# A change to a kernel

A Trainium2 kernel in raw Bass. Each change is traced through the code before it is run; then its result is given, and at the end why.

## The inputs

From the reference program:

~~~python
D_MODEL = 2048
BATCH = 1
SEQ = 256
DEPTH = 1
N_META = 16
BLOCK_Q = 128
ROPE_THETA = 500000.0
EPS = 1e-6
N_DIFF_HEADS = 8
DIFF_HEAD_DIM = 64
DIFF_V_DIM = 2 * DIFF_HEAD_DIM
DIFF_ROT_DIM = DIFF_HEAD_DIM // 4
N_FOX_HEADS = 8
FOX_HEAD_DIM = 128
N_BRANCH = 2
DIFF_QK_W = N_DIFF_HEADS * 2 * DIFF_HEAD_DIM
DIFF_V_W = N_DIFF_HEADS * DIFF_V_DIM
FOX_W = N_FOX_HEADS * FOX_HEAD_DIM
W_IN_SPLITS = (DIFF_QK_W, DIFF_QK_W, DIFF_V_W, FOX_W, FOX_W, FOX_W, N_FOX_HEADS, D_MODEL, D_MODEL)
W_IN_COLS = sum(W_IN_SPLITS)
PEER_HEADS = 8
PEER_N_KEYS = 128
PEER_N_EXPERTS = PEER_N_KEYS * PEER_N_KEYS
PEER_KEY_DIM = 128
PEER_HALF = PEER_KEY_DIM // 2
PEER_TOPK = 16
PEER_CHUNK = 128
kernel_name = 'hybrid_diff_fox_peer_meta'
_drawn_inputs = setup_inputs
def setup_inputs(seed: int = 0) -> dict:
    key = jax.random.key(seed)
    ks = jax.random.split(key, 24)
    f32 = jnp.float32
    nrm = lambda k, shape, sc: jax.random.normal(k, shape, f32) * sc
    L_ = DEPTH
    return {
        'x': nrm(ks[0], (BATCH, SEQ, D_MODEL), 1.0),
        'meta_tokens': nrm(ks[1], (N_META, D_MODEL), 1.0),
        'norm_mix_g': 1.0 + nrm(ks[2], (L_, D_MODEL), 0.02),
        'w_in': nrm(ks[3], (L_, D_MODEL, W_IN_COLS), D_MODEL ** -0.5),
        'b_forget': 2.0 + nrm(ks[4], (L_, N_FOX_HEADS), 0.5),
        'b_gate': nrm(ks[5], (L_, N_BRANCH, D_MODEL), 0.02),
        'diff_q_norm_g': 1.0 + nrm(ks[6], (L_, DIFF_HEAD_DIM), 0.02),
        'diff_k_norm_g': 1.0 + nrm(ks[7], (L_, DIFF_HEAD_DIM), 0.02),
        'fox_q_norm_g': 1.0 + nrm(ks[8], (L_, FOX_HEAD_DIM), 0.02),
        'fox_k_norm_g': 1.0 + nrm(ks[9], (L_, FOX_HEAD_DIM), 0.02),
        'lambda_q1': nrm(ks[10], (L_, DIFF_HEAD_DIM), 0.1),
        'lambda_k1': nrm(ks[11], (L_, DIFF_HEAD_DIM), 0.1),
        'lambda_q2': nrm(ks[12], (L_, DIFF_HEAD_DIM), 0.1),
        'lambda_k2': nrm(ks[13], (L_, DIFF_HEAD_DIM), 0.1),
        'diff_subln_g': 1.0 + nrm(ks[14], (L_, DIFF_V_DIM), 0.02),
        'w_branch_diff': nrm(ks[15], (L_, DIFF_V_W, D_MODEL), DIFF_V_W ** -0.5),
        'w_branch_fox': nrm(ks[16], (L_, FOX_W, D_MODEL), FOX_W ** -0.5),
        'w_out': nrm(ks[17], (L_, D_MODEL, D_MODEL), D_MODEL ** -0.5),
        'norm_peer_g': 1.0 + nrm(ks[18], (L_, D_MODEL), 0.02),
        'peer_w_query': nrm(ks[19], (L_, D_MODEL, PEER_HEADS * PEER_KEY_DIM), D_MODEL ** -0.5),
        'peer_sub_keys': nrm(ks[20], (L_, PEER_HEADS, 2, PEER_N_KEYS, PEER_HALF), PEER_HALF ** -0.5),
        'peer_expert_u': nrm(ks[21], (L_, PEER_N_EXPERTS, D_MODEL), D_MODEL ** -0.5),
        'peer_expert_v': nrm(ks[22], (L_, PEER_N_EXPERTS, D_MODEL), PEER_HEADS ** -0.5),
    }
def setup_inputs(seed=0):
    import zlib
    import numpy as np
    out = dict(_drawn_inputs(seed))
    spreads = {}
    factors = {'b_gate': 5.61,
     'diff_q_norm_g': 3.004,
     'diff_k_norm_g': 3.153,
     'fox_q_norm_g': 17.527,
     'fox_k_norm_g': 18.597,
     'lambda_q1': 6.328,
     'diff_subln_g': 9.302,
     'norm_peer_g': 11.389}
    for name, (base, spread) in spreads.items():
        noise = np.random.default_rng([zlib.crc32(name.encode()), seed]).standard_normal(out[name].shape)
        drawn = base * np.exp(spread * noise) if base else spread * noise
        out[name] = __import__('jax').numpy.asarray(drawn.astype(out[name].dtype))
    for name, factor in factors.items():
        out[name] = (out[name] * factor).astype(out[name].dtype)
    return out
~~~

## The kernel

This version passes the check below. Parts that the changes do not touch are left out, as marked.

~~~python
import numpy as np
from contextlib import ExitStack
import concourse.bass as bass
from concourse import mybir
F32 = mybir.dt.float32
F32R = mybir.dt.float32r
U32 = mybir.dt.uint32
BF16 = mybir.dt.bfloat16
ACT = mybir.ActivationFunctionType
ALU = mybir.AluOpType
AX = mybir.AxisListType
ds = bass.ds
P = 128
D = 2048
KC = D // P
META = 16
T = 256
L = META + T
HEADS = 8
PER_HEAD = 10
NK = 128
TOPK = 16
# ... lines 23 to 29 left out
LAM_INIT = 0.2
HALF = 1024
# ... lines 32 to 35 left out
F_BRANCH = B_W_IN
F_OUT = F_BRANCH + B_BRANCH
F_QUERY = F_OUT + B_OUT
F_U = F_QUERY + B_QUERY
F_V = F_U + B_U
BLOCKS = F_V + B_V
PIECES = [(0, 2), (2, 4), (4, 8), (8, 12), (12, 16)]
STARTS = {a: n for n, (a, b) in enumerate(PIECES)}
QK_AT = {"dq": (0, T), "dk": (T, L), "fq": (T + L, T), "fk": (2 * T + L, L)}
QK_W = 2 * (T + L)
PAIRS = (0, 2, 6, 7, 8, 9)
# ... lines 47 to 52 stand in the diff
FIRST_CONSTS = P + 1
PARAMS = [("g_mix", KC), ("g_peer", KC), ("b_gate", 2 * KC), ("g_dq", 1), ("g_dk", 1), ("g_fq", 1), ("g_fk", 1),
          ("g_sub", 1), ("b_forget", 1), ("lambdas", 256), ("w_forget", KC * HEADS), ("sub_keys", HEADS * NK)]
def columns(table):
    at, out = 0, {}
# ... lines 58 to 62 left out
    at, width = columns(CONSTS)
# ... lines 64 to 92 left out
def spread(ap, dim, n):
    shape = list(ap.shape)
    shape[dim] = n
    return ap.broadcast_to(shape)
class Chain:
    def __init__(self, eng, sem):
        self.eng, self.sem, self.base, self.n = eng, sem, 0, 0
    def link(self, ins, before_max=False):
        self.n += 1
        ins.then_inc(self.sem, 1)
        self.eng.wait_ge(self.sem, self.base + self.n)
        if before_max:
            self.stand(self.n)
# ... lines 106 to 113 stand in the diff
        self.base, self.n = self.start + turns * self.per_turn, 0
def hybrid_layer(nc, stream, u_cols, u_rows, v_rows, x_t, params, consts, h1_rows, gates_at, cum_at, out):
    with ExitStack() as ctx:
        def sb(name, cols, dt=F32):
            return ctx.enter_context(nc.sbuf_tensor(name, [P, cols], dt))
        def sem(name):
            return ctx.enter_context(nc.semaphore(name))
# ... lines 121 to 123 left out
        whi = sb("whi", 4 * HALF, F32R)
        wlo = sb("wlo", 2 * HALF, F32R)
        small = sb("small", 1472)
        psum = ctx.enter_context(nc.psum_tensor("psum", [P, 8 * 512], F32))
        def bank(b, a=0, w=512):
            return psum[:, b * 512 + a:b * 512 + a + w]
# ... lines 130 to 132 left out
            def take(self, w):
                a = self.a
                self.a += w
                assert self.a <= self.b, (self.a, self.b)
                return arena[:, a:a + w]
            def again(self):
                return Region(self.first, self.b)
# ... lines 140 to 147 left out
        xT = low.take(KC * L).rearrange("p (k t) -> p k t", k=KC)
        r_gates = low.sub(2 * KC * T)
        p_sb = low.take(p_w)
        scal = low.take(16)
# ... lines 152 to 155 left out
        c_sb = high.take(c_w)
        C = {n: c_sb[:, a:a + w] for n, (a, w) in c_at.items()}
        C.update({n: p_sb[:, a:a + w] for n, (a, w) in p_at.items()})
        wf = C["w_forget"].rearrange("p (k h) -> p k h", k=KC)
        neg_lam = scal[:, 0:1]
# ... lines 161 to 172 stand in the diff
        qk_std = w1.take(QK_W)
        qk = w1.take(QK_W)
        assert w1.a <= r_work.a + KC * L
        w1.a = w0.a
# ... lines 177 to 180 left out
        vT = [w1.take(L), small[:, T:T + L]]
# ... lines 182 to 205 left out
        best, index, gate_exp = (late.take(TOPK) for n in range(3))
# ... lines 207 to 238 left out
        xhi, xlo = (xr[:, n * KC * L:(n + 1) * KC * L].rearrange("p (k t) -> p k t", k=KC) for n in range(2))
# ... lines 240 to 284 left out
        def f(ap):
            return ap.bitcast(F32)
# ... lines 287 to 289 left out
        bank_free = sem("bank_free")
        low_copied, low_added = sem("x_lo_half_copied"), sem("x_lo_half_added")
        loaded, x_loaded = sem("constants_loaded"), [sem(f"x_loaded{n}") for n in range(4)]
# ... lines 293 to 298 stand in the diff
        forget_abs, cum_done, cum_stored, cum_moved, lam_dots, lam_exp = (
            sem("forget_abs"), sem("cum_done"), sem("cum_stored"), sem("cum_moved"), sem("lambda_dots"),
            sem("lambda_exp"))
# ... lines 302 to 306 left out
        pt_done, pt_ready, pv_done, o_ready = sem("p_transposed"), sem("p_ready"), sem("pv_done"), sem("heads_out")
        sig_done, key_scores, scores_sb = sem("sigmoids"), sem("head_key_scores"), sem("head_scores_in_sbuf")
# ... lines 309 to 311 left out
        padding_set = sem("padding_set")
# ... lines 313 to 332 left out
        def hi_half(act, base, k):
            s = k % 4
            act.wait_ge(landed[s], base * 4 + 16 * (k // 4 + 1))
            nc.scalar.activation(whi[:, s * HALF:(s + 1) * HALF], raw[:, s * HALF:(s + 1) * HALF],
                                 ACT.Copy).then_inc(hi_done, 1)
        def lo_half(dve, base, k):
            s = k % 4
            dve.wait_ge(hi_done, base + k + 1)
            nc.vector.tensor_tensor(wlo[:, k % 2 * HALF:(k % 2 + 1) * HALF], raw[:, s * HALF:(s + 1) * HALF],
                                    f(whi[:, s * HALF:(s + 1) * HALF]), ALU.subtract).then_inc(lo_done, 1)
# ... lines 343 to 349 left out
        def lo_block(dve, b):
# ... lines 351 to 354 left out
            if split:
                for z in range(2):
                    if z:
                        dve.wait_ge(hi_done, 2 * F_U + 2 * b + 2)
                    nc.vector.tensor_tensor(lows[b % 2][:, z], *(t[:, z] for t in halves), ALU.subtract).then_inc(lo_done, 1)
            else:
# ... lines 361 to 379 stand in the diff
                    sp.wait_ge(lo_done, i * 4 + (s + 1))
                    load(i * 4 + (4 + s), s)
            def load_block(b):
                sp.dma_start(slots[b % 3], u_blocks[b] if b < B_U else v_blocks[b - B_U]).then_inc(block_landed[b % 3], 16)
# ... lines 384 to 386 left out
            def move_picks(h):
                sp.wait_ge(picked[1], h + 1)
                if h > 1:
                    sp.wait_ge(moved[h % 2], 64 * (h // 2))
# ... lines 391 to 429 left out
        def _(pe):
# ... lines 431 to 459 left out
            def pair_block(base, k, b_free, b, both, hi, split=None):
                pe.wait_ge(bank_free, b_free)
                first, second = {}, {}
                if split is not None:
                    first, second = ({a - c: split + n + 1 for n, (a, _) in enumerate(PIECES) if c <= a < c + 8}
                                     for c in (0, 8))
                pair_half(base, k, b, both[0:8], hi[0:8], True, False, first)
                pair_half(base, k + 1, b, both[8:16], hi[8:16], False, True, second)
            def mul_block(base, k, b_free, acc, hi, lo, split=None):
                pe.wait_ge(bank_free, b_free)
                first, second = {}, {}
                if split is not None:
                    first, second = ({a - c: split + n + 1 for n, (a, b) in enumerate(PIECES) if c <= a < c + 8}
# ... lines 473 to 514 stand in the diff
                        pe.wait_ge(roped, i + 1)
                        for n, keys in enumerate(KEYS):
                            for c, b in enumerate((3, 6)):
# ... lines 518 to 547 left out
                    if p in (8, 9):
                        j = p - 8
                        pe.wait_ge(pt_ready, i * 2 + j + 1)
                        pe.wait_ge(o_ready, i * 2 + j + 1)
                        pe.wait_ge(v_ready, i * 2 + j + 1)
                        if j:
                            mm(bank(7, 0, T), C["mean128"], o_sq, start=True, stop=True).then_inc(o_ms, 1)
                        mm(bank(2, j * T, T), v[j][:, 0:P], pT[j][:, 0:T], start=True, stop=False)
                        mm(bank(2, j * T + P - META, META + P), v[j][:, P:2 * P], pT[j][:, T:T + META + P],
# ... lines 557 to 562 stand in the diff
                base = i * 4 + 2 * F_BRANCH
                pair_half(base, 2 * q, 2 + q % 2, both[0:8], hi[0:8], True, True, split[0])
                pair_half(base, 2 * q + 1, q % 2, both[8:16], hi[8:16], True, True, split[1])
# ... lines 566 to 682 left out
            def last_value_block(c):
# ... lines 684 to 692 left out
                for n in range(4):
                    last = mm(psum[0:TS, (4 + n) * 512:(5 + n) * 512], Whi[q][:, P:TD], lo_w[n], start=False, stop=True,
                              skip_group_check=True)
                    if n % 2:
                        last.then_inc(low_products, 1)
                for n in range(4):
# ... lines 699 to 701 left out
                    mm(bank(n), Whi[q][:, 0:P], lo_w[n], start=False, stop=True,
                       skip_group_check=True).then_inc(last_products, 1)
            last_value_block(B_V - 1)
        @block.scalar
        def _(act):
# ... lines 707 to 741 stand in the diff
                        hi_half(act, i * 20, 2 * p + 4)
                        A(sm[:, 18:19], C["eps"], ACT.Sqrt)
                    act.wait_ge(half_done, i * 20 + 2 * p + 2)
# ... lines 745 to 773 stand in the diff
                            last = A(rope_a[a:a + 32, :], qk[b:b + 32, 0:T + L], ACT.Copy)
                        last.then_inc(rot_done, 1)
                    if p in (2, 4):
                        q, k = (("dq", "dk"), ("fq", "fk"))[p // 2 - 1]
# ... lines 778 to 781 left out
                        A(qk_std[:, at:at + n], bank(3 if p == 2 else 4, 0, L), ACT.Sqrt,
                          bias=eps).then_inc(head_std, 1)
                    if p in (5, 6):
# ... lines 785 to 788 left out
                        for c in ((0, 1), (2,))[j]:
                            act.wait_ge(masked, i * 3 + c + 1)
                            for n, keys in enumerate(KEYS):
                                s = prob[c][:, n * KEYS[0]:n * KEYS[0] + keys]
                                last = A(s, s, ACT.Exp, scale=-1.0, bias=neg_max[:, 2 * c + n:2 * c + n + 1],
                                         accum_out=zsum[:, 2 * c + n:2 * c + n + 1])
                            last.then_inc(exped, 1)
                    if p in (8, 9):
                        j = p - 8
                        act.wait_ge(pv_done, i * 2 + j + 1)
                        if j == 0:
# ... lines 800 to 805 stand in the diff
                    act.wait_ge(heads_normed, HEADS)
# ... lines 807 to 815 stand in the diff
                A(br[j], bank(2 * (1 - j) + q, T, T), ACT.Copy).then_inc(low_copied, 1)
            def branch_hi(i, m):
# ... lines 818 to 823 stand in the diff
                    sigmoids(i, q)
                    branch_hi(i, 2 * q)
                    branch_hi(i, 2 * q + 1)
# ... lines 827 to 838 left out
            with act.Fori(0, B_OUT // 2) as i:
                for q in range(2):
                    for j in range(2):
                        act.wait_ge(half_done, i * 4 + (2 * F_OUT + 2 * q + j + 1))
                        if j:
                            act.wait_ge(bank_free, i * 2 + (F_OUT + q + 3))
                            A(h2_sq[:, ds(i * 2 + q, 1), :], h1T[:, ds(i * 2 + q, 1), :], ACT.Square
                              ).then_inc(sq_done, 1)
                        hi_half(act, i * 4 + 2 * F_OUT, 2 * q + 4 + j)
            act.wait_ge(ms_done, 2)
            A(rstd2, bank(7, 0, T), ACT.Sqrt, bias=eps).then_inc(std_done, 1)
            act.wait_ge(rows_ps, 1)
            A(rows[:, D + HALF:2 * D], bank(0, 0, HALF), ACT.Copy).then_inc(rows_act, 1)
            for a, b in PIECES:
                act.wait_ge(normed, KC + b)
                A(zhi[:, a:b], h2[:, a:b, :].rearrange("p k (g t) -> p k g t", t=TS), ACT.Copy).then_inc(split_hi, 1)
            act.wait_ge(rows_ps, 3)
            A(rows[:, 0:D], bank(2, 0, D), ACT.Copy)
            A(rows[:, D:D + HALF], bank(6, 0, HALF), ACT.Copy).then_inc(rows_act, 1)
            act.wait_ge(rows_act, 2)
            act.dma_start(h1_rows, rows).then_inc(rows_out, 16)
            act.wait_ge(normed, 2 * KC)
            A(x_twice, spread(h2[:, :, TD:T].unsqueeze(2), 2, 2), ACT.Copy).then_inc(x_doubled, 1)
            def head_scores(h):
                act.wait_ge(key_scores, h + 1)
                if h == 0:
                    act.wait_ge(split_lo, 20)
                if h == 3:
# ... lines 867 to 870 left out
            def route_scores(t):
                act.wait_ge(scores_sb, t // 2 + 1)
                act.wait_ge(sc_taken, t + 1)
                A(sc, st[:, t // 2, 1 - t % 2, :, :], ACT.Copy).then_inc(sc_ready, 1)
# ... lines 875 to 932 left out
            for j in range(2):
                act.wait_ge(low_products, j + 1)
                A(low_rows[0:TS, j * HALF:(j + 1) * HALF], psum[TS:P, 2048 + j * HALF:2048 + (j + 1) * HALF],
                  ACT.Copy).then_inc(low_sb, 1)
            for n in range(4):
                act.wait_ge(last_products, n + 1)
                A(arena[:, n * 512:(n + 1) * 512], bank(n), ACT.Copy).then_inc(out_sb, 1)
                if n % 2:
                    act.wait_ge(res_sb, n // 2 + 1)
                    act.dma_start(out[P:TD, n // 2 * HALF:(n // 2 + 1) * HALF],
# ... lines 943 to 948 stand in the diff
            pool.dma_start(cum_at, fg[2][0:HEADS, :]).then_inc(cum_stored, 16)
            pool.wait_ge(cum_stored, 16)
            pool.dma_start(cum_keys, cum_at.rearrange("h t -> (h t)").unsqueeze(0).broadcast_to([P, HEADS * L])
# ... lines 952 to 971 left out
            for h in range(HEADS):
                pool.wait_ge(o_ready, 2 * h + 1)
                pool.dma_start(blank[:, h * width:(h + 1) * width].rearrange("p (a n) -> p a n", n=P),
                               spread(zeros.unsqueeze(1), 1, width // P)).then_inc(zeroed, 16)
                if h == 0:
# ... lines 977 to 982 stand in the diff
                s = row_buffer(n)
                if n >= RING:
                    pool.wait_ge(row_used, n - (RING if n <= ROWS else 2) + 1)
# ... lines 986 to 989 left out
            def scatter(b, at, gate):
                pool.indirect_dma_start(every, bass.IndirectOffsetOnAxis(at.bitcast(U32), 0), gate, None,
                                        compute_op=ALU.add).then_inc(scattered[b], 16)
# ... lines 993 to 1024 left out
            for n in range(ROWS, 2 * ROWS):
                gather(n)
        @block.vector
# ... lines 1028 to 1082 stand in the diff
                                                  qk_std[:, at:at + n], ALU.mult, ALU.mult)
                def mask_max(c, b, mask):
                    for n, keys in enumerate(KEYS):
                        a = n * KEYS[0]
                        last = V.tensor_tensor_reduce(out=prob[c][:, a:a + keys], in0=bank(b, a, keys),
                                                      in1=mask[:, a:a + keys], scale=-1.0, scalar=3e38,
# ... lines 1089 to 1107 stand in the diff
                        if (p, j) == (3, 1):
                            normed_piece("dq")
                            normed_piece("dk").then_inc(head_normed, 1)
                        if (p, j) == (4, 1):
# ... lines 1112 to 1115 left out
                            V.tensor_tensor(qk[:, 0:T + L], rope_b, rope_a, ALU.add).then_inc(roped, 1)
# ... lines 1117 to 1155 left out
                            V.scalar_tensor_tensor(o, o, C["g_sub"], o_std, ALU.mult, ALU.mult
                                                   ).then_inc(heads_normed, 1)
                        if (p, j) in ((7, 1), (8, 1)):
# ... lines 1159 to 1161 left out
                            V.tensor_copy(pT[c][:, 0:T], bank(b, 0, T))
                            V.tensor_copy(pT[c][:, T + META:T + META + P], bank(b, T, P))
                            V.tensor_copy(pT[c][0:META, T:T + META], psum[0:META, b * 512 + 4 * P - META:b * 512 + 4 * P])
# ... lines 1165 to 1170 stand in the diff
                dve.wait_ge(split_hi, count + n + 1)
                V.tensor_tensor(ylo[:, a:b, :], src, f(yhi[:, a:b, :]), ALU.subtract).then_inc(split_lo, 1)
            dve.wait_ge(heads_normed, HEADS)
            for n, (a, b) in enumerate(PIECES):
                piece_lo(oT[:, a % HEADS:a % HEADS + b - a, 0 if a >= HEADS else 1, :], n, 5)
            def merge_product(i, q, j):
                dve.wait_ge(half_done, i * 4 + (2 * F_BRANCH + 2 * q + j + 1))
                if j == 0:
                    lo_half(dve, i * 4 + 2 * F_BRANCH, 2 * q + 2)
                    dve.wait_ge(sig_done, i * 2 + q + 1)
# ... lines 1181 to 1389 left out
    dq, dk, dv, fq, fk, fv, wf, ga, gb = (w_in[:, a:b] for a, b in zip(cuts[:-1], cuts[1:]))
# ... lines 1391 to 1393 left out
    dq, dk = (w.reshape(D, HEADS, P)[:, :, turned].reshape(D, n) for w in (dq, dk))
# ... lines 1395 to 1400 left out
    first = cols.reshape(KC, P, F_U, P).transpose(2, 1, 0, 3).reshape(F_U, P, D)
# ... lines 1402 to 1405 left out
    for at, part in ((0, first), (F_U, u[0:2])):
# ... lines 1407 to 1409 left out
    x_t = np.ascontiguousarray(tokens.T.reshape(KC, P, L).transpose(1, 0, 2).reshape(P, KC * L))
    at, width = columns(PARAMS)
    params = np.zeros((P, width), np.float32)
# ... lines 1413 to 1418 left out
    put("g_dq", np.tile(inputs["diff_q_norm_g"][0][half], 2)[:, None])
# ... lines 1420 to 1437 left out
    gates_at = nc.dram_tensor("gates", (P, NK, TD), F32, kind="Internal").ap()
# ... lines 1439 to 1443 left out
~~~

## The check

Each version is built for the chip and then run in the instruction-level simulator with its race detector on. The run must end, and the outputs must be finite and agree with the reference within bounds. A version can fail by a data race, a semaphore race, a deadlock, NaN or inf, wrong values, a read of memory that it has not written, or a refusal by the build. The simulator fills memory that was never written with NaN and refuses most reads of bytes that still belong to an earlier tile. The race detector takes semaphore waits and drains, with what follows from them, as order. Queue order serves between TensorE's matmuls and transposes, except in the row-tile case below; on another engine it does not order a compute instruction's write after an earlier compute instruction's read, whatever the distance. It also counts as data races, when nothing orders them, two engines on one PSUM bank and 32-partition quadrant, reads included; two matmuls from different row tiles of one tiling mode into one bank and quadrant; and two Pool instructions in which different Q7 cores both read or both write the same 16 partitions, the cores being counted from each operand's start partition. A wait on an engine's compute instruction covers its earlier compute instructions. Most reads of SBUF or PSUM bytes last written under another tensor's name are refused, padding included.

## Change 1, to the kernel above

~~~diff
--- before.py
+++ after.py
@@ -47,6 +47,7 @@
 KEYS = (META + P, META + 2 * P)
 SC_W = sum(KEYS)
 PT_W = 2 * P + META + P + META
+WF_LO, WF_W = 32, 32 + HEADS
 CONSTS = [("mean2048", P), ("eps", 1), ("rope_cos", T + L), ("rope_sin", T + L), ("mask", SC_W), ("mean64", P),
           ("mean128", P), ("ident", P), ("one", 1),
           ("iota16", TOPK), ("token", 2), ("coef", 4)]
@@ -106,8 +107,8 @@
     def stand(self, n):
         n %= 32
         self.eng.memset(self.spare[:, n:n + 1], 0.0)
-    def enter(self, i, per_turn):
-        self.start = self.base + self.n
+    def enter(self, i, per_turn, first=0):
+        self.start = self.base + self.n - first * per_turn
         self.base, self.n, self.per_turn = self.start + i * per_turn, 0, per_turn
     def leave(self, turns):
         assert self.n == self.per_turn, (self.n, self.per_turn)
@@ -161,12 +162,14 @@
         gates = r_gates.again().take(2 * KC * T).rearrange("p (g t) -> p g t", g=2 * KC)
         oT = r_o.again().take(2 * HEADS * T).rearrange("p (h j t) -> p h j t", h=HEADS, j=2)
         w0 = r_work.again()
-        hn = w0.take(KC * L).rearrange("p (k t) -> p k t", k=KC)
+        w0.take(KC * L)
         rstd0 = w0.take(L)
         fg = [w0.take(L) for _ in range(4)]
         lam_t = w0.take(64)
-        sums = [small[:, n * L:(n + 1) * L] for n in range(4)]
-        wf_hi, wf_lo = (whi[:, 3 * HALF + n * P:3 * HALF + (n + 1) * P] for n in range(2))
+        x_sq = r_gates.again().take(KC * L).rearrange("p (n k t) -> p n k t", n=4, k=KC // 4)
+        wf_all = whi[:, HALF:HALF + WF_W * KC].rearrange("p (k c) -> p k c", c=WF_W)
+        wf_hi, wf_pad, wf_lo = wf_all[:, :, 0:HEADS], wf_all[:, :, HEADS:WF_LO], wf_all[:, :, WF_LO:WF_W]
+        factor, factor_q = rstd0[:, 0:L], rstd0[:, META:L]
         w1 = r_work.again()
         qk_raw = w1.take(QK_W)
         qk_sq = w1.take(QK_W)
@@ -293,6 +296,8 @@
         first_loaded, params_loaded, sums_done = sem("first_constants_loaded"), sem("params_loaded"), sem("sums_done")
         wf_split, wf_rest = sem("forget_weights_hi"), sem("forget_weights_lo")
         sq_done, ms_done, std_done = sem("squares_done"), sem("mean_square_done"), sem("std_done")
+        g_loaded, squared, gates_scaled, forget_low = (
+            sem("norm_weights_loaded"), sem("head_squares"), sem("gates_scaled"), sem("forget_low_rows"))
         h2_weighted, h1_summed = sem("h2_weighted"), sem("h1_squares_summed")
         normed, split_hi, split_lo = sem("normed"), sem("x_hi_done"), sem("x_lo_done")
         forget_ps, forget_z, forget_e = sem("forget_logits"), sem("forget_z"), sem("forget_ln")
@@ -361,19 +366,23 @@
                 nc.vector.tensor_tensor(lows[b % 2], *halves, ALU.subtract).then_inc(lo_done, 2)
         @block.sync
         def _(sp):
-            for k in range(0, KC, 4):
-                sp.dma_start(xT[:, k:k + 4, :].rearrange("p k t -> p (k t)"),
-                             x_t[:, k * L:(k + 4) * L]).then_inc(x_loaded[k // 4], 16)
-                if k == 0:
-                    sp.dma_start(c_sb[:, 0:FIRST_CONSTS], consts[:, 0:FIRST_CONSTS]).then_inc(first_loaded, 16)
+            def load_x(n):
+                sp.dma_start(xT[:, 4 * n:4 * n + 4, :].rearrange("p k t -> p (k t)"),
+                             x_t[:, 4 * n * L:4 * (n + 1) * L]).then_inc(x_loaded[n], 16)
             def load(h, s):
                 sp.dma_start(raw[:, s * HALF:(s + 1) * HALF], stream[ds(h, 1), :, :].rearrange("a p n -> (a p) n")
                              ).then_inc(landed[s], 16)
-            for s in range(2):
-                load(s, s)
-            sp.dma_start(p_sb, params).then_inc(params_loaded, 16)
+            load_x(0)
+            sp.dma_start(p_sb[:, 0:KC], params[:, 0:KC]).then_inc(g_loaded, 16)
+            load(0, 0)
+            load_x(1)
+            load_x(2)
+            load(1, 1)
+            load_x(3)
+            sp.dma_start(c_sb[:, 0:FIRST_CONSTS], consts[:, 0:FIRST_CONSTS]).then_inc(first_loaded, 16)
             for s in range(2, 4):
                 load(s, s)
+            sp.dma_start(p_sb[:, KC:], params[:, KC:]).then_inc(params_loaded, 16)
             sp.dma_start(c_sb[:, FIRST_CONSTS:], consts[:, FIRST_CONSTS:]).then_inc(loaded, 16)
             with sp.Fori(0, F_U // 2 - 1) as i:
                 for s in range(4):
@@ -473,42 +482,44 @@
                                      for c in (0, 8))
                 mul_half(base, k, acc, hi[0:8], lo[0:8], True, False, first)
                 mul_half(base, k + 1, acc, hi[8:16], lo[8:16], False, True, second)
-            pe.wait_ge(first_loaded, 16)
-            for n in range(4):
-                pe.wait_ge(sums_done, n + 1)
-                last = mm(bank(7, 0, L), C["mean2048"], sums[n], start=n == 0, stop=n == 3)
-            last.then_inc(ms_done, 1)
-            pe.wait_ge(wf_rest, 1)
-            for k in range(KC):
-                if k in STARTS:
-                    pe.wait_ge(split_lo, STARTS[k] + 1)
-                for n, (w, x) in enumerate(((wf_hi, xhi), (wf_hi, xlo), (wf_lo, xhi))):
-                    last = mm(psum[0:HEADS, 6 * 512:6 * 512 + L], w[:, k * HEADS:(k + 1) * HEADS], x[:, k, :],
-                              start=k == 0 and n == 0, stop=k == KC - 1 and n == 2)
-            last.then_inc(forget_ps, 1)
-            pe.wait_ge(loaded, 16)
             kv = ([xhi[:, k, :] for k in range(KC)], [xlo[:, k, :] for k in range(KC)])
             qg = ([x_both[:, k, :, META:L] for k in range(KC)], [xhi[:, k, META:L] for k in range(KC)])
-            with pe.Fori(0, HEADS) as i:
-                def piece(name, a=0, w=None):
-                    at, n = QK_AT[name]
-                    return qk[:, at + a:at + (n if w is None else a + w)]
-                def sq(name):
-                    at, n = QK_AT[name]
-                    return qk_sq[:, at:at + n]
+            def factor_and_forget():
+                pe.wait_ge(first_loaded, 16)
+                pe.wait_ge(sums_done, 1)
+                for n in range(4):
+                    last = mm(bank(7, 0, L), C["mean2048"], x_sq[:, 0, n, :], start=n == 0, stop=n == 3)
+                last.then_inc(ms_done, 1)
+                pe.wait_ge(wf_rest, 1)
+                for k in range(KC):
+                    mm(psum[0:WF_W, 6 * 512:6 * 512 + L], wf_all[:, k, :], xhi[:, k, :], start=k == 0, stop=k == KC - 1,
+                       skip_group_check=True)
+                    last = mm(psum[0:HEADS, 6 * 512:6 * 512 + L], wf_hi[:, k, :], xlo[:, k, :], start=False, stop=k == KC - 1,
+                              skip_group_check=True)
+                last.then_inc(forget_ps, 1)
+                pe.wait_ge(loaded, 16)
+            def piece(name, a=0, w=None):
+                at, n = QK_AT[name]
+                return qk[:, at + a:at + (n if w is None else a + w)]
+            def sq(name):
+                at, n = QK_AT[name]
+                return qk_sq[:, at:at + n]
+            def head(i, first):
                 for p in range(PER_HEAD):
                     wide = p in (1, 3, 4, 5)
                     if wide:
                         mul_block(i * 20, 2 * p, i * PER_HEAD + p + 1, bank(p % 2, 0, L), *kv)
                     else:
-                        pair_block(i * 20, 2 * p, i * PER_HEAD + p + 1, p % 2, *qg)
+                        pair_block(i * 20, 2 * p, i * PER_HEAD + p + 1, p % 2, *qg, 0 if first and p == 0 else None)
+                    if first and p == 1:
+                        factor_and_forget()
                     if p == 2:
-                        pe.wait_ge(bank_free, i * PER_HEAD + 4)
+                        pe.wait_ge(squared, i * 4 + 2)
                         pe.wait_ge(o_ready, i * 2 + 1)
                         mm(bank(2, 0, T), C["mean64"], sq("dq"), start=True, stop=True)
                         mm(bank(3, 0, L), C["mean64"], sq("dk"), start=True, stop=True).then_inc(head_ms, 1)
                     if p == 4:
-                        pe.wait_ge(bank_free, i * PER_HEAD + 6)
+                        pe.wait_ge(squared, i * 4 + 4)
                         mm(bank(2, T, T), C["mean128"], sq("fq"), start=True, stop=True)
                         mm(bank(4, 0, L), C["mean128"], sq("fk"), start=True, stop=True).then_inc(head_ms, 1)
                     if p == 5:
@@ -557,6 +568,9 @@
                            start=False, stop=False)
                         mm(bank(2, j * T + T - META, META), v[j][:, 2 * P:3 * P], pT[j][:, T + META + P:PT_W],
                            start=False, stop=True).then_inc(pv_done, 1)
+            head(0, True)
+            with pe.Fori(1, HEADS) as i:
+                head(i, False)
             hi, both = [yhi[:, k, :] for k in range(KC)], [y_both[:, k] for k in range(KC)]
             def branch_block(i, q, split):
                 pe.wait_ge(bank_free, i * 2 + (F_BRANCH + q + 1))
@@ -707,35 +721,40 @@
             A = nc.scalar.activation
             ch = Chain(act, act_s)
             eps = C["eps"]
-            for k in range(0, KC, 4):
-                act.wait_ge(x_loaded[k // 4], 16)
-                A(hn[:, k:k + 4, :], xT[:, k:k + 4, :], ACT.Square).then_inc(sq_done, 1)
-            hi_half(act, 0, 0)
+            act.nop().then_inc(bank_free, 2)
+            act.nop().then_inc(o_ready, 1)
+            act.wait_ge(g_loaded, 16)
+            for n, (a, b) in enumerate(PIECES):
+                act.wait_ge(x_loaded[a // 4], 16)
+                for k in range(a, b):
+                    last = A(xhi[:, k, :], xT[:, k, :], ACT.Identity, scale=C["g_mix"][:, k:k + 1])
+                last.then_inc(split_hi, 1)
+                if n == 1:
+                    hi_half(act, 0, 0)
+                if n == 3:
+                    hi_half(act, 0, 1)
+            hi_half(act, 0, 2)
+            hi_half(act, 0, 3)
             act.wait_ge(first_loaded, 16)
             A(scal[:, 8:9], C["eps"], ACT.Sqrt)
-            act.wait_ge(ms_done, 1)
-            A(rstd0, bank(7, 0, L), ACT.Sqrt, bias=eps).then_inc(std_done, 1)
-            act.wait_ge(params_loaded, 16)
-            A(wf_hi, C["w_forget"], ACT.Copy).then_inc(wf_split, 1)
-            hi_half(act, 0, 1)
-            act.nop().then_inc(bank_free, 2)
-            act.nop().then_inc(o_ready, 1)
-            for a, b in PIECES:
-                act.wait_ge(normed, b)
-                A(xhi[:, a:b, :], hn[:, a:b, :], ACT.Copy).then_inc(split_hi, 1)
-            hi_half(act, 0, 2)
-            z8 = fg[0][0:HEADS, :]
-            act.wait_ge(forget_ps, 1)
-            hi_half(act, 0, 3)
-            A(z8, psum[0:HEADS, 6 * 512:6 * 512 + L], ACT.Identity, bias=C["b_forget"][0:HEADS, :]).then_inc(forget_z, 1)
-            act.wait_ge(lam_dots, 1)
-            A(scal[:, 4:6], scal[:, 2:4], ACT.Exp).then_inc(lam_exp, 1)
-            act.wait_ge(forget_abs, 1)
-            ch.link(A(fg[2][0:HEADS, :], fg[1][0:HEADS, :], ACT.Exp))
-            A(fg[3][0:HEADS, :], fg[2][0:HEADS, :], ACT.Ln, bias=C["one"][0:HEADS, 0:1]).then_inc(forget_e, 1)
-            act.wait_ge(padding_set, 1)
-            with act.Fori(0, HEADS) as i:
-                names = ["dq", "dk", "fq", "fk"]
+            def token_factor():
+                act.wait_ge(params_loaded, 16)
+                A(wf_hi, wf, ACT.Copy)
+                A(wf_pad.rearrange("p k (r h) -> p k r h", h=HEADS), spread(wf.unsqueeze(2), 2, WF_LO // HEADS - 1),
+                  ACT.Copy).then_inc(wf_split, 1)
+                hi_half(act, 0, 4)
+                act.wait_ge(ms_done, 1)
+                A(rstd0, bank(7, 0, L), ACT.Sqrt, bias=eps).then_inc(std_done, 1)
+            def forget_gates():
+                A(fg[3][0:HEADS, :], psum[WF_LO:WF_W, 6 * 512:6 * 512 + L], ACT.Copy).then_inc(forget_low, 1)
+                act.wait_ge(lam_dots, 1)
+                A(scal[:, 4:6], scal[:, 2:4], ACT.Exp).then_inc(lam_exp, 1)
+                act.wait_ge(forget_abs, 1)
+                ch.link(A(fg[2][0:HEADS, :], fg[1][0:HEADS, :], ACT.Exp))
+                A(fg[3][0:HEADS, :], fg[2][0:HEADS, :], ACT.Ln, bias=C["one"][0:HEADS, 0:1]).then_inc(forget_e, 1)
+                act.wait_ge(padding_set, 1)
+            names = ["dq", "dk", "fq", "fk"]
+            def head(i, first):
                 for p in range(PER_HEAD):
                     if p == 9:
                         act.wait_ge(half_done, i * 20 + 2 * p + 1)
@@ -745,29 +764,31 @@
                     if p in (0, 2):
                         at, n = QK_AT[names[p]]
                         A(qk_raw[:, at:at + n], bank(p % 2, T, T), ACT.Copy).then_inc(low_copied, 1)
-                    elif p < 4:
-                        at, n = QK_AT[names[p]]
-                        A(qk_raw[:, at:at + n], bank(p % 2, 0, n), ACT.Copy)
-                        A(qk_sq[:, at:at + n], bank(p % 2, 0, n), ACT.Square).then_inc(bank_free, 1)
-                    elif p < 6:
-                        A(vT[p - 4], bank(p % 2, 0, L), ACT.Copy).then_inc(bank_free, 1)
-                    else:
+                    elif p > 5:
                         g = i * 4 + (p - 6)
-                        A(gates[:, ds(g, 1), :].rearrange("p a t -> p (a t)"), bank(p % 2, T, T), ACT.Identity,
-                          bias=C["b_gate"][:, ds(g, 1)]).then_inc(low_copied, 1)
+                        A(gates[:, ds(g, 1), :].rearrange("p a t -> p (a t)"), bank(p % 2, T, T), ACT.Copy
+                          ).then_inc(low_copied, 1)
                     if p == 9:
                         act.wait_ge(o_ms, i + 1)
                         A(o_std, bank(7, 0, T), ACT.Sqrt, bias=eps).then_inc(o_std_done, 1)
-                    for j in range(2):
-                        if (p, j) != (9, 0):
-                            hi_half(act, i * 20, 2 * p + 4 + j)
-                    if p in PAIRS:
-                        act.wait_ge(low_added, i * len(PAIRS) + (PAIRS.index(p) + 1))
-                        if p < 4:
-                            at, n = QK_AT[names[p]]
-                            A(qk_sq[:, at:at + n], qk_raw[:, at:at + n], ACT.Square).then_inc(bank_free, 1)
+                    if first and p == 0:
+                        token_factor()
+                    elif not (first and p == 1):
+                        for j in range(2):
+                            if (p, j) != (9, 0):
+                                hi_half(act, i * 20, 2 * p + 4 + j)
+                    if p < 4:
+                        if p % 2:
+                            act.wait_ge(bank_free, i * PER_HEAD + p + 3)
                         else:
-                            act.nop().then_inc(bank_free, 1)
+                            act.wait_ge(low_added, i * 2 + (p // 2 + 1))
+                        at, n = QK_AT[names[p]]
+                        A(qk_sq[:, at:at + n], qk_raw[:, at:at + n], ACT.Square).then_inc(squared, 1)
+                    if first and p == 1:
+                        act.wait_ge(forget_ps, 1)
+                        for k in range(5, 8):
+                            hi_half(act, 0, k)
+                        forget_gates()
                     if p == 4:
                         act.wait_ge(head_normed, i * 2 + 1)
                         for a, b in ((0, 32), (32, 0), (64, 96), (96, 64)):
@@ -800,6 +821,9 @@
                             A(o_sq, bank(2, 0, T), ACT.Square)
                         A(oT[:, ds(i, 1), j, :].rearrange("p a t -> p (a t)"), bank(2, j * T, T),
                           ACT.Copy).then_inc(o_ready, 1)
+            head(0, True)
+            with act.Fori(1, HEADS) as i:
+                head(i, False)
             act.wait_ge(o_ready, 2 * HEADS + 1)
             for a, b in PIECES:
                 if a == HEADS:
@@ -807,9 +831,10 @@
                 A(yhi[:, a:b, :], oT[:, a % HEADS:a % HEADS + b - a, 0 if a >= HEADS else 1, :],
                   ACT.Copy).then_inc(split_hi, 1)
             def sigmoids(i, q):
-                gs = [gates[:, ds(i * 2 + q + KC * n, 1), :].rearrange("p a t -> p (a t)") for n in range(2)]
-                A(gs[0], gs[0], ACT.Sigmoid)
-                A(gs[1], gs[1], ACT.Sigmoid).then_inc(sig_done, 1)
+                for n in range(2):
+                    g = gates[:, ds(i * 2 + q + KC * n, 1), :].rearrange("p a t -> p (a t)")
+                    last = A(g, g, ACT.Sigmoid, bias=C["b_gate"][:, ds(i * 2 + q + KC * n, 1)])
+                last.then_inc(sig_done, 1)
             def branch_low(i, m):
                 q, j = m // 2, m % 2
                 act.wait_ge(bank_free, i * 2 + (F_BRANCH + q + 2))
@@ -818,6 +843,7 @@
                 act.wait_ge(half_done, i * 4 + (2 * F_BRANCH + m + 1))
                 branch_low(i, m)
                 hi_half(act, i * 4 + 2 * F_BRANCH, m + 4)
+            act.wait_ge(gates_scaled, 4 * HEADS)
             last = B_BRANCH // 2 - 1
             with act.Fori(0, last) as i:
                 for q in range(2):
@@ -943,6 +969,10 @@
                                   res[0:TS, n // 2 * HALF:(n // 2 + 1) * HALF]).then_inc(stored, 16)
         @block.gpsimd
         def _(pool):
+            for n in range(4):
+                pool.wait_ge(x_loaded[n], 16)
+                at = xT[:, 4 * n:4 * n + 4, :]
+                nc.gpsimd.tensor_tensor(x_sq[:, n], at, at, ALU.mult).then_inc(sq_done, 1)
             nc.gpsimd.memset(padded, 0.0).then_inc(padding_set, 1)
             nc.gpsimd.memset(zeros, 0.0).then_inc(zero_set, 1)
             pool.wait_ge(cum_done, 1)
@@ -977,6 +1007,10 @@
                     pool.wait_ge(loaded, 16)
                     pool.wait_ge(cum_moved, 48)
                 mask_head(h)
+                for p in range(6, PER_HEAD):
+                    g = gates[:, h * 4 + p - 6, :]
+                    pool.wait_ge(bank_free, h * PER_HEAD + p + 3)
+                    nc.gpsimd.tensor_tensor(g, g, factor_q, ALU.mult).then_inc(gates_scaled, 1)
             pool.wait_ge(zeroed, 16 * HEADS)
             every = gates_at.rearrange("p c t -> (p c t)").unsqueeze(1)
             def gather(n):
@@ -1028,55 +1062,58 @@
         def _(dve):
             V = nc.vector
             ch = Chain(dve, dve_s)
-            for n in range(4):
-                dve.wait_ge(sq_done, n + 1)
-                V.tensor_reduce(sums[n], hn[:, 4 * n:4 * n + 4, :].rearrange("p k t -> p t k"), AX.X,
-                                ALU.add).then_inc(sums_done, 1)
-            lo_half(dve, 0, 0)
-            dve.wait_ge(std_done, 1)
-            ch.link(V.reciprocal(rstd0, rstd0))
-            def x_lo(n):
-                a, b = PIECES[n]
+            dve.wait_ge(g_loaded, 16)
+            for n, (a, b) in enumerate(PIECES):
                 dve.wait_ge(split_hi, n + 1)
-                V.tensor_tensor(xlo[:, a:b, :], hn[:, a:b, :], f(xhi[:, a:b, :]), ALU.subtract).then_inc(split_lo, 1)
-            dve.wait_ge(params_loaded, 16)
-            for n, (a, b) in enumerate(PIECES):
                 for k in range(a, b):
-                    V.scalar_tensor_tensor(hn[:, k, :], xT[:, k, :], C["g_mix"][:, k:k + 1], rstd0, ALU.mult,
-                                           ALU.mult).then_inc(normed, 1)
-                if n:
-                    x_lo(n - 1)
-                else:
-                    dve.wait_ge(wf_split, 1)
-                    V.tensor_tensor(wf_lo, C["w_forget"], f(wf_hi), ALU.subtract).then_inc(wf_rest, 1)
-            x_lo(len(PIECES) - 1)
+                    last = V.scalar_tensor_tensor(xlo[:, k, :], xT[:, k, :], C["g_mix"][:, k:k + 1], f(xhi[:, k, :]), ALU.mult,
+                                                  ALU.subtract)
+                last.then_inc(split_lo, 1)
+                if n == 2:
+                    lo_half(dve, 0, 0)
             lo_half(dve, 0, 1)
-            for n in range(2):
-                a = C["lambdas"][:, n * 128:n * 128 + 64]
-                b = C["lambdas"][:, n * 128 + 64:n * 128 + 128]
-                last = V.tensor_tensor_reduce(out=lam_t, in0=a, in1=b, scale=1.0, scalar=0.0, op0=ALU.mult,
-                                              op1=ALU.add, accum_out=scal[:, 2 + n:3 + n])
-                if n == 0:
-                    ch.link(last)
-            last.then_inc(lam_dots, 1)
-            ch.link(V.tensor_scalar(C["g_dq"], C["g_dq"], 64 ** -0.5, None, ALU.mult))
-            ch.link(V.tensor_scalar(C["g_fq"], C["g_fq"], 128 ** -0.5, None, ALU.mult))
-            ch.link(V.tensor_scalar(C["g_sub"], C["g_sub"], 1.0 - LAM_INIT, None, ALU.mult))
-            dve.wait_ge(loaded, 16)
-            dve.wait_ge(lam_exp, 1)
-            ch.link(V.tensor_tensor(scal[:, 6:7], scal[:, 4:5], scal[:, 5:6], ALU.subtract))
-            ch.link(V.tensor_scalar(neg_lam, scal[:, 6:7], -1.0, -LAM_INIT, ALU.mult, ALU.add))
-            z, a_, e_, l_ = (fg[n][0:HEADS, :] for n in range(4))
-            dve.wait_ge(forget_z, 1)
-            ch.link(V.tensor_scalar(a_, z, -1.0, None, ALU.mult))
-            V.tensor_tensor(a_, a_, z, ALU.min).then_inc(forget_abs, 1)
-            dve.wait_ge(forget_e, 1)
-            ch.link(V.tensor_scalar(z, z, 0.0, None, ALU.min))
-            ch.link(V.tensor_tensor(z, z, l_, ALU.subtract))
-            V.tensor_tensor_scan(e_, C["one"][0:HEADS, :].broadcast_to([HEADS, L]), z, 0.0, ALU.mult, ALU.add).then_inc(cum_done, 1)
-            dve.wait_ge(padding_set, 1)
-            with dve.Fori(0, HEADS) as i:
-                ch.enter(i, 10)
+            def square_pairs():
+                for n in (0, 2):
+                    dve.wait_ge(sq_done, n + 2)
+                    ch.link(V.tensor_tensor(x_sq[:, n], x_sq[:, n], x_sq[:, n + 1], ALU.add))
+            def square_sum():
+                V.tensor_tensor(x_sq[:, 0], x_sq[:, 0], x_sq[:, 2], ALU.add).then_inc(sums_done, 1)
+                dve.wait_ge(wf_split, 1)
+                V.tensor_tensor(wf_lo, wf, f(wf_hi), ALU.subtract).then_inc(wf_rest, 1)
+                dve.wait_ge(params_loaded, 16)
+                for n in range(2):
+                    a = C["lambdas"][:, n * 128:n * 128 + 64]
+                    b = C["lambdas"][:, n * 128 + 64:n * 128 + 128]
+                    last = V.tensor_tensor_reduce(out=lam_t, in0=a, in1=b, scale=1.0, scalar=0.0, op0=ALU.mult,
+                                                  op1=ALU.add, accum_out=scal[:, 2 + n:3 + n])
+                    if n == 0:
+                        ch.link(last)
+                last.then_inc(lam_dots, 1)
+                ch.link(V.tensor_scalar(C["g_dq"], C["g_dq"], 64 ** -0.5, None, ALU.mult))
+                ch.link(V.tensor_scalar(C["g_fq"], C["g_fq"], 128 ** -0.5, None, ALU.mult))
+                ch.link(V.tensor_scalar(C["g_sub"], C["g_sub"], 1.0 - LAM_INIT, None, ALU.mult))
+            def token_factor():
+                dve.wait_ge(std_done, 1)
+                ch.link(V.reciprocal(rstd0, rstd0))
+            def forget_gates():
+                z, a_, e_, l_ = (fg[n][0:HEADS, :] for n in range(4))
+                dve.wait_ge(forget_low, 1)
+                ch.link(V.tensor_tensor(z, psum[0:HEADS, 6 * 512:6 * 512 + L], l_, ALU.add))
+                ch.link(V.tensor_tensor(z, z, factor[0:HEADS, :], ALU.mult))
+                ch.link(V.tensor_scalar(z, z, C["b_forget"][0:HEADS, :], None, ALU.add))
+                ch.link(V.tensor_scalar(a_, z, -1.0, None, ALU.mult))
+                V.tensor_tensor(a_, a_, z, ALU.min).then_inc(forget_abs, 1)
+                dve.wait_ge(lam_exp, 1)
+                ch.link(V.tensor_tensor(scal[:, 6:7], scal[:, 4:5], scal[:, 5:6], ALU.subtract))
+                ch.link(V.tensor_scalar(neg_lam, scal[:, 6:7], -1.0, -LAM_INIT, ALU.mult, ALU.add))
+                dve.wait_ge(forget_e, 1)
+                ch.link(V.tensor_scalar(z, z, 0.0, None, ALU.min))
+                ch.link(V.tensor_tensor(z, z, l_, ALU.subtract))
+                dve.wait_ge(loaded, 16)
+                V.tensor_tensor_scan(e_, C["one"][0:HEADS, :].broadcast_to([HEADS, L]), z, 0.0, ALU.mult,
+                                     ALU.add).then_inc(cum_done, 1)
+                dve.wait_ge(padding_set, 1)
+            def head(i, first):
                 def normed_piece(name):
                     at, n = QK_AT[name]
                     return V.scalar_tensor_tensor(qk[:, at:at + n], qk_raw[:, at:at + n], C["g_" + name],
@@ -1089,19 +1126,41 @@
                                                       op0=ALU.add, op1=ALU.min,
                                                       accum_out=neg_max[:, 2 * c + n:2 * c + n + 1])
                     last.then_inc(masked, 1)
+                def evict(p):
+                    if p in PAIRS:
+                        dve.wait_ge(low_copied, i * len(PAIRS) + (PAIRS.index(p) + 1))
+                        if p < 4:
+                            at = QK_AT["dq" if p == 0 else "fq"][0]
+                            into = qk_raw[:, at:at + T]
+                        else:
+                            into = gates[:, ds(i * 4 + (p - 6), 1), :].rearrange("p a t -> p (a t)")
+                        V.tensor_tensor(into, bank(p % 2, 0, T), into, ALU.add).then_inc(bank_free, 1)
+                        if p < 4:
+                            dve.wait_ge(bank_free, i * PER_HEAD + p + 3)
+                            V.tensor_tensor(into, into, factor_q, ALU.mult).then_inc(low_added, 1)
+                    else:
+                        at = QK_AT["dk" if p == 1 else "fk"][0]
+                        into = qk_raw[:, at:at + L] if p < 4 else vT[p - 4]
+                        V.tensor_tensor(into, bank(p % 2, 0, L), factor, ALU.mult).then_inc(bank_free, 1)
                 for p in range(PER_HEAD):
                     for j in range(2):
                         dve.wait_ge(half_done, i * 20 + 2 * p + j + 1)
+                        if first and (p, j) == (1, 1):
+                            evict(1)
                         if (p, j) != (7, 0):
                             lo_half(dve, i * 20, 2 * p + j + 2)
-                        if j and p in PAIRS:
-                            dve.wait_ge(low_copied, i * len(PAIRS) + (PAIRS.index(p) + 1))
-                            if p < 4:
-                                at = QK_AT["dq" if p == 0 else "fq"][0]
-                                into = qk_raw[:, at:at + T]
-                            else:
-                                into = gates[:, ds(i * 4 + (p - 6), 1), :].rearrange("p a t -> p (a t)")
-                            V.tensor_tensor(into, bank(p % 2, 0, T), into, ALU.add).then_inc(low_added, 1)
+                        if first and p < 2:
+                            if (p, j) == (0, 0):
+                                square_pairs()
+                            if (p, j) == (0, 1):
+                                square_sum()
+                            if (p, j) == (1, 0):
+                                token_factor()
+                                evict(0)
+                            if (p, j) == (1, 1):
+                                forget_gates()
+                        elif j:
+                            evict(p)
                         if (p, j) == (3, 0):
                             dve.wait_ge(head_std, i * 2 + 1)
                             ch.link(V.reciprocal(qk_std[:, 0:T + L], qk_std[:, 0:T + L]))
@@ -1165,6 +1224,10 @@
                             a = (7 * 512 + 4 * P if c == 0 else 6 * 512 + P) - META
                             V.tensor_copy(pT[c][0:META, T + META + P:PT_W], psum[0:META, a:a + META]
                                           ).then_inc(pt_ready, 1)
+            head(0, True)
+            with dve.Fori(1, HEADS) as i:
+                ch.enter(i, 10, 1)
+                head(i, False)
                 ch.leave(HEADS)
             def piece_lo(src, n, count):
                 a, b = PIECES[n]
~~~

### Trace

1. Hunks in order.
   - Constants: `WF_LO, WF_W = 32, 40`.
   - `Chain.enter`: a `first` offset.
   - Buffers: `hn` and `sums` go. `x_sq` lies over the gates region, `wf_all` in `whi` slot 1, and `factor` is `rstd0`.
   - Semaphores: `g_loaded`, `squared`, `gates_scaled`, `forget_low` are new.
   - SP: loads reordered, `params` split in two.
   - PE: mean-square and forget matmuls move behind block 1 of head 0. Head 0 is peeled, and `squared` replaces two `bank_free` waits.
   - ACT: `xhi` comes straight from `xT` times g. There is a new prologue, squares read `qk_raw`, the gate bias moves into the sigmoid, and a `gates_scaled` wait is added.
   - Pool: squares x and scales the gates.
   - DVE: `xlo` is direct, `evict` scales by the token factor and increments `bank_free`, and head 0 is peeled.

2. Chain. With `first=1`, `start` is old − 10, so trip i=1 has base old, trip 7 has old + 60, and `leave(8)` gives old + 70. Seven trips of 10 links follow, so this agrees. `evict` adds no link, so `n == 10` stands.

3. Buffers. `x_sq` is 16·272 = 4352 columns inside a region of 2·16·256 = 8192. The first gate write is ACT's at p=6 of head 0, after `act.wait_ge(ms_done, 1)`, which follows PE's read. `qk_raw` to `qk` take 4·1056 = 4224 columns, under 4352, and `w1.a = w0.a` then skips past `rstd0` and `fg`, so the longer-lived factor is not overlaid there.

4. Does `wf_all` (columns 1024 to 1663 of `whi`, slot 1) collide with weight half 1? `hi_half(act, 0, 1)` fills slot 1. ACT then waits `half_done` ≥ 2 before `token_factor` writes `wf_hi`, by when PE has consumed half 1, whose low half DVE had made. Slot 1 is refilled by `hi_half(act, 0, 5)` only behind `act.wait_ge(forget_ps, 1)`, and DVE's read of `wf_hi` precedes `wf_rest`, on which PE waited. Ordered.

5. All 40 columns of `wf_all` are written: 0–7, 8–31 (three copies), and 32–39 by DVE. The first matmul has `start`, M=40, so quadrants 0 and 1 are cleared and set; the Trainium skill's PSUM page gives that granularity. The M=8 matmul then accumulates in quadrant 0. ACT reads psum rows 32–39, DVE rows 0–7 after `forget_low`: different quadrants, and ordered as well.

6. Does head 0 lock up at the start?
   - PE block 0 waits `bank_free` 1 (the nop gave 2) and `split_lo` 1 to 5. Block 1 waits for 2.
   - DVE at (0,0) makes `lo_half` 2. At (0,1) it makes `lo_half` 3, sends `sums_done` and waits `wf_split`, which ACT gives after `half_done` 2.
   - PE gives `ms_done`, ACT gives `std_done`. DVE at (1,0) needs `hi_done` 5; ACT's `hi_half(act, 0, 4)` stands before its `ms_done` wait.
   - `evict(0)` brings `bank_free` to 3 and waits for 3. `evict(1)` brings 4; ACT at p=1 waits for 4, squares dk, then waits `forget_ps`.
   - DVE's `lo_half` 5 needs `hi_done` 6, which ACT supplies after `forget_ps`, and PE needs only `wf_rest` for that. The start runs through.

7. Middle head i=3. `bank_free` is 32 on entry; block p waits 30 + p + 1, so p=0 needs 31 and p=2 needs 33, which follows `evict(0)`. `low_added` is now two per head: waits 7 and 8 match. `low_copied` stays six per head. `squared` waits 14 and 16 match four squares per head. DVE overwriting `qk_raw` follows ACT's squares through `squared`, PE and `half_done`.

8. Gates. Pool waits `bank_free` 10h + p + 3, exactly the value `evict(p)` leaves (h=0, p=6: 9; h=7, p=9: 82). `factor_q` was written earlier on DVE under the same cover. 32 increments meet `act.wait_ge(gates_scaled, 4 * HEADS)`. The sigmoid bias index equals the gate index, i·2+q+16n. Nothing in head h's gate eviction needs the mask of head h+1, so Pool does not lock the heads.

9. Removed blocks and their semaphore counts. `sq_done`: four from ACT before, four from Pool now, so the later base survives. `ms_done` and `std_done`: one each, as before, so `act.wait_ge(ms_done, 2)` is meetable. `split_hi` and `split_lo`: five each, as `piece_lo(..., n, 5)` expects. `sums_done` falls from 4 to 1; its only printed waiter asks for 1.

10. `normed`. The old DVE prologue ran for all 16 k:
    `V.scalar_tensor_tensor(hn[:, k, :], ..., ALU.mult).then_inc(normed, 1)`,
    16 increments. That line is removed. No added line increments `normed`; `normed_piece`, `head_normed` and `heads_normed` are other names. Yet unchanged ACT code after the output projection still says `act.wait_ge(normed, KC + b)` for b = 2, 4, 8, 12, 16, then `act.wait_ge(normed, 2 * KC)`: values 18, 20, 24, 28, 32.

11. Could the unprinted, unchanged DVE code supply more than 16? The increments for `h2` are not printed. In the passing version the count stood at 16 when they began, and the wait for 18 had to mean chunks 0 and 1 of `h2` ready, the wait for 32 all sixteen: one increment per chunk. Two per chunk would have let 18 pass with chunk 1 unwritten, and ACT's `zhi` copy would have raced in a version that passes. So the later phase gives 16, and the total is now 16.

12. Follow the values. When DVE has normalised `h2`, `normed` is at most 16. ACT stands at 18 for piece (0, 2), `split_hi` never passes 10, and the expert blocks' low splits and matmuls wait behind it. ACT's later head scores and stores never issue. No other waiter lifts the count.

13. Remaining places. The split `params` load is gated by `g_loaded` for columns 0–15 and `params_loaded` for the rest. Pool's in-place gate scaling uses equal start partitions. `fg[3]` is rewritten only after `forget_abs`. No earlier race was found in the printed lines.

14. Forecast: the mixing half should run in order. ACT then stops for ever at `normed` ≥ 18, since the removed prologue's sixteen increments have no successor while the waits keep their `KC` offset. This holds on every schedule. The verdict is a hang.

Verdict before the run: it deadlocks (chance of passing: 4 in 100).

### Result

The version deadlocked.

~~~text
DeadlockException: Deadlock detected!
simulate(): machine quiescent with 45 timeline(s) still parked — deadlock:
  core 0 I-10721: parked on SemWait { wait: SyncWait { sync_type: semaphore, id: 108, ant_name: Some("lo_done"), wait_mode: sem_ge_reg, wait_value: None, wait_reg: Some("SP_tmp_91") }, receive_overhead_ns: 0 }
  core 0 I-2311: parked on SemWait { wait: SyncWait { sync_type: semaphore, id: 134, ant_name: Some("x_lo_done"), wait_mode: sem_ge_imm, wait_value: Some(16), wait_reg: None }, receive_overhead_ns: 29 }
~~~

## Trying a fix

Step 10 found it: the sixteen prologue increments of `normed` are gone, so ACT stands at 18. `x_lo_done` is `split_lo`; its wait for 16 and SP's on `lo_done` likely follow. Missing is the base of `KC`; one `act.nop` restores it for any left-out waiter too.

~~~diff
--- before.py
+++ after.py
@@ -724,4 +724,5 @@
             act.nop().then_inc(bank_free, 2)
             act.nop().then_inc(o_ready, 1)
+            act.nop().then_inc(normed, KC)
             act.wait_ge(g_loaded, 16)
             for n, (a, b) in enumerate(PIECES):
~~~

The `nop` brings `normed` to 16 before any `h2` chunk, so the waits for 18 to 32 again count those chunks. It precedes ACT's own waits, and the later DVE increments follow ACT's `split_hi`, so no semaphore race is expected. The risks are a second stale count in left-out lines, for instance on `low_added`, whose total fell from six to two per head, and wrong values hidden behind the hang. Chance of passing: 83 in 100.

The patched version passed the check.

The pass confirms that the missing base of sixteen held the kernel. The patch cures it and adds no order between engines: the `nop` only restores the count. Lowering the two printed waits to `b` and `KC` is another place to mend; any waiter in left-out lines that carries the offset would need the same. That DVE makes the `h2` increments is a guess at left-out lines. The pass shows no stale `low_added` count. The patched version was not run on a chip.

## Why change 1 failed

The rule comes from the code: an absolute wait must be reachable by the increments that are left. Before the change, the prologue's sixteen increments made the offset in `KC + b` true. A chip would likely hang too: the Trainium skill's page on debugging hangs lists unsatisfiable semaphore waits as a cause of kernel hangs.

The trace in hindsight. The forecast was right, and steps 10 and 11 decided it. Step 11 inferred the unprinted `h2` increments; the patched version starts from 16 and passes the wait for 32, so they number at least sixteen, and the deadlock fits sixteen. Step 12 is false at "`split_hi` never passes 10": five prologue pieces, five head pieces and the five `zhi` pieces make only 15, while `act.wait_ge(split_lo, 20)` and the parked wait for 16 imply five more low pieces, with five more high pieces likely in left-out lines before `zhi`. `split_hi` then likely stops at 15. The conclusion is unaffected. The pass supports the step 6 start-up order and the gate scaling of step 8 under the check; it does not prove them for a chip.

To carry over. When a change removes a block that increments a semaphore, recount the total and every later absolute wait on it, including the unchanged waits that carry an offset for the removed increments.
